# A change to a kernel

A Trainium2 kernel in raw Bass. Each change is traced through the code before it is run; then its result is given, and at the end why.

## The inputs

From the reference program:

~~~python
D_MODEL = 1024
BATCH = 1
SEQ = 256
DEPTH = 2
HEAD_DIM = 64
NSA_HEADS = 8
NSA_GROUPS = 2
CMP_BLOCK = 32
CMP_STRIDE = 16
CMP_HIDDEN = 256
SEL_BLOCK = 64
SEL_TOPK = 8
NSA_WINDOW = 512
SWA_HEADS = 8
SWA_GROUPS = 2
SWA_WINDOW = 128
FOX_HEADS = 8
FOX_GATE_BIAS = 3.0
Q_BLOCK = 128
REL_BUCKETS = 32
REL_MAX_DIST = 128
D_FF = 2816
N_BRANCH = 3
LN_EPS = 1e-5
DN_ALPHA = (2 * DEPTH) ** 0.25
DN_BETA = (8 * DEPTH) ** -0.25
W_A = NSA_HEADS * HEAD_DIM
KV_A = NSA_GROUPS * HEAD_DIM
W_B = SWA_HEADS * HEAD_DIM
KV_B = SWA_GROUPS * HEAD_DIM
W_C = FOX_HEADS * HEAD_DIM
D_IN = W_A + 6 * KV_A + 3 * NSA_HEADS + W_B + 2 * KV_B + 3 * W_C + FOX_HEADS
N_MIXERS = 2
SSD_D_INNER = 2 * D_MODEL
SSD_HEAD_DIM = 64
SSD_N_HEADS = SSD_D_INNER // SSD_HEAD_DIM
SSD_N_GROUPS = 4
SSD_HEADS_PER_GROUP = SSD_N_HEADS // SSD_N_GROUPS
SSD_D_STATE = 128
SSD_D_CONV = 4
SSD_CHUNK = 128
SSD_CONV_DIM = SSD_D_INNER + 2 * SSD_N_GROUPS * SSD_D_STATE
ATT_HEAD_DIM = 64
ROPE_THETA = 500000.0
def setup_inputs(seed=0):
    out = dict(first_inputs(seed))
    for name, value in second_inputs(seed + 1).items():
        if name != "x":
            out[name + "_2"] = value
    return out
def setup_inputs(seed=0):
    import zlib
    import numpy as np
    out = dict(_drawn_inputs(seed))
    spreads = {}
    factors = {'cmp_pe_k': 28.302,
     'cmp_pe_v': 5.167,
     'swa_sinks': 7.675,
     'fox_b_f': 39.64,
     'b_gate': 51.826,
     'ssd_conv_b_2': 3.151,
     'ssd_d_2': 30.103,
     'ssd_norm_w_2': 5.033,
     'moe_b_router_group_2': 18.366,
     'moe_b_router_expert_2': 6.492}
    for name, (base, spread) in spreads.items():
        noise = np.random.default_rng([zlib.crc32(name.encode()), seed]).standard_normal(out[name].shape)
        drawn = base * np.exp(spread * noise) if base else spread * noise
        out[name] = jnp.asarray(drawn.astype(out[name].dtype))
    for name, factor in factors.items():
        out[name] = (out[name] * factor).astype(out[name].dtype)
    return out
~~~

## The kernel

This version passes the check below. Parts that the changes do not touch are left out, as marked.

~~~python
from contextlib import ExitStack, contextmanager
import numpy as np
import concourse.bass as bass
from concourse import mybir
F32 = mybir.dt.float32
F32R = mybir.dt.float32r
I32 = mybir.dt.int32
ALU = mybir.AluOpType
ACT = mybir.ActivationFunctionType
AX = mybir.AxisListType.X
P = 128
D = 1024
# ... lines 13 to 16 left out
HD = 64
SCALE = HD ** -0.5
# ... lines 19 to 42 left out
    def __init__(self, sem, credit=0):
        self.sem = sem
        self.base = credit
        self.issued = credit
    def one(self):
        self.issued += 1
        return 1
    def at(self, n):
        return self.base + n
class Chain:
    def __init__(self, sem):
        self.sem = sem
# ... lines 55 to 59 left out
class WeightStream:
    def __init__(self, ring, landed, used):
# ... lines 62 to 64 left out
        self.used = used
# ... lines 66 to 68 left out
        self.before = []
# ... lines 70 to 94 left out
    def freed(self, pos):
        self.used_total += 1
        self.release[pos] = (self.used, self.used_total)
# ... lines 98 to 100 left out
    def turns(self, source, n):
# ... lines 102 to 110 left out
        for q in range(RING):
            pos = p0 + (n - 1) * TURN + q
            self.last[q] = pos
            self.release[pos] = (self.used, used0 + pos - p0 + 1)
# ... lines 115 to 134 left out
    def add(self, pos, cut, shape, last=False):
# ... lines 136 to 151 left out
        pos, cut, _ = self.all[n]
# ... lines 153 to 159 left out
        pos, cut, _ = self.all[n]
# ... lines 161 to 238 left out
class HeadCounts:
    def __init__(self, c):
        def sem(name):
            return c.counted(f"pairs_{name}")
        self.scores = sem("scores_in_psum")
        self.logits = sem("logits_and_least")
        self.exps = sem("exponentials_and_sums")
        self.probs = sem("probs_scaled")
        self.pt_ps = sem("probs_transposed_in_psum")
        self.probsT = sem("probs_transposed")
        self.out_ps = sem("head_outputs_in_psum")
        self.kept = sem("head_outputs_kept")
# ... lines 251 to 260 left out
class RouterCounts:
    def __init__(self, c):
        self.hi = c.counted("router_upper_part_ready")
        self.split = c.counted("router_parts_ready")
        self.ps = c.counted("router_logits_in_psum")
        self.kept = c.counted("router_logits_kept")
# ... lines 267 to 285 left out
class Core:
    def __init__(self, nc, ctx, a, out):
# ... lines 288 to 292 left out
        def sb(name, shape, dtype=F32):
            return ctx.enter_context(nc.sbuf_tensor(name, shape, dtype))
# ... lines 295 to 309 left out
        self.ps = ctx.enter_context(nc.psum_tensor("ps", [P, 8, 512], F32))
# ... lines 311 to 327 left out
        self.acc = self.counted("first_tokens_accumulated")
# ... lines 329 to 355 left out
        used = ctx.enter_context(nc.semaphore("weights_used"))
        self.stream = WeightStream(self.ring, landed, used)
# ... lines 358 to 414 left out
    nc, a, ps, block = c.nc, c.a, c.ps, c.block
# ... lines 416 to 525 left out
def ffn_stage(c, plan, load_norm, load_first=None):
    ps, s, block = c.ps, c.stream, c.block
# ... lines 528 to 530 left out
    with ExitStack() as scope:
        def sb(name, shape, dtype=F32R):
            return scope.enter_context(c.nc.sbuf_tensor(f"{name}_{c.lent}", shape, dtype))
# ... lines 534 to 545 left out
        def _(pe):
# ... lines 547 to 574 left out
            down(CHUNKS - 1, 1, 0).then_inc(c.acc.sem, c.acc.one())
# ... lines 576 to 609 left out
    done = [(c.acc.sem, c.acc.issued), (c.units.done, U[-1] + 1)]
# ... lines 611 to 619 left out
    nc, ps, block = c.nc, c.ps, c.block
# ... lines 621 to 756 left out
class MixPlan:
    def __init__(self, c, l):
        s, a = c.stream, c.a
        w = a["w_in"][l]
        def pair(c0, i):
            def part(g, h):
                lo, src = (2 * h + g) * HD, c0 + 256 * g + (2 * i + h) * HD
                return (lambda v: cols8(v)[:, :, lo:lo + HD]), w[:, src:src + HD].rearrange("(k p) n -> p k n", p=P)
# ... lines 765 to 782 left out
        def head_pairs(w, r):
            def part(g):
                return (lambda v: rows2(v)[HD * g:HD * g + HD, :, :]), w[4 * HD * g + P * r:4 * HD * g + P * (r + 1), :].rearrange("(k p) n -> p k n", p=HD)
# ... lines 786 to 790 left out
def mix_buffers(c):
# ... lines 792 to 806 left out
    b["vcmp"] = c.take(2 * HD).rearrange("p (g n) -> p g n", g=2)
# ... lines 808 to 832 left out
def mix_projection_stage(c, plan, b, l):
    nc, s, a, ps, block = c.nc, c.stream, c.a, c.ps, c.block
    K = c.proj
# ... lines 836 to 857 left out
    def _(pe):
# ... lines 859 to 874 left out
        def decays():
            pe.wait_ge(K.log_f.sem, K.log_f.at(2))
            for t in range(TT):
                mm = pe.matmul(ps[0:72, 2, 0:S], b["lf"][:, t, :], c.tri[:, t, :], start=(t == 0), stop=(t == 1))
                if t == 0:
                    mm.then_inc(s.used, 4)
# ... lines 881 to 888 left out
        def close_compressed():
# ... lines 890 to 897 left out
            for g in range(2):
                for j in range(2):
                    mm = pe.matmul(ps[:, 2, 64 + g * HD:64 + (g + 1) * HD], b["hidR"][:, j, g, :, :].rearrange("p k n -> p (k n)"),
# ... lines 901 to 978 left out
    def _(dve):
        ch = c.dve_chain
        for g in range(TILES):
# ... lines 982 to 1014 left out
            if g == KV + 2:
                dve.wait_ge(K.log_act.sem, K.log_act.at(1))
                for lo in (0, HD):
                    ins = dve.scalar_tensor_tensor(b["lf"][:, :, lo:lo + 8], b["lt"][:, 0, :, :], 0.0, b["lt"][:, 1, :, :], ALU.min, ALU.subtract)
# ... lines 1019 to 1024 left out
            if g == CLOSE + 1:
                dve.wait_ge(K.cmp_ps.sem, K.cmp_ps.at(3))
                dve.tensor_copy(b["kcT"], ps[:, 2, 0:NC_CMP])
                dve.tensor_copy(b["vcmp"], ps[:, 2, 64:64 + 2 * HD].rearrange("p (g n) -> p g n", g=2)).then_inc(K.cmp_kept.sem, K.cmp_kept.one())
    c.small.issued += 64
    c.next_stage()
class Pair:
    def __init__(self, acc, k, values, bias, first=True, last=True, cmp=False, sink=None, fox=None, gate=None):
        self.acc = acc
# ... lines 1034 to 1042 left out
def mix_pairs(b):
    def grouped(branch):
        return [lambda t, g=g: b["v"][:, branch, t, g * HD:(g + 1) * HD] for g in range(2)]
# ... lines 1046 to 1049 left out
    for i in range(4):
        pairs.append(Pair(8 + i, b["kT"][:, 3 + i, :], [lambda t, h=h: b["vc"][:, t, h * HD:(h + 1) * HD] for h in (2 * i, 2 * i + 1)],
                          (16, 16), fox=(2 * i, 2 * i + 1)))
    return pairs
SLOTS_AT = ((0, S), (S, P))
KEYS_CMP = (NC_CMP, 7)
def heads_stage(c, plan, b, l, load_norm):
    nc, s, ps = c.nc, c.stream, c.ps
    K = c.heads
# ... lines 1059 to 1063 left out
        at, n = SLOTS_AT[slot]
        return tile[:, at:at + n]
    turns = []
    for p in pairs:
        if p.acc not in turns:
            turns.append(p.acc)
    def out_bank(p):
        return 4 + turns.index(p.acc) % 2
    P_ = c.proj
    s.release[plan.out[3]] = (c.acc.sem, c.acc.at(2))
    if True:
# ... lines 1075 to 1079 left out
        def _(pe):
            owed = [0]
            def scores(n):
                p = pairs[n]
                if n >= 1:
                    pe.wait_ge(K.logits.sem, K.logits.at(4 * n))
                for slot in range(2):
                    t = slice((1 - slot) * P, (2 - slot) * P)
                    keys = SLOTS_AT[slot][1]
                    for h in range(2):
                        lo = HD * h
                        m = pe.matmul(part(ps[:, h, :], slot), qT[lo:lo + HD, p.acc, t], p.k[lo:lo + HD, 0:keys],
                                      start=True, stop=p.fox is None)
                    if p.fox is not None:
                        for which in range(2):
                            for h in range(2):
                                r = slice(HD * h, HD * h + 8)
                                one = c.ident[r, HD * h + p.fox[h]:HD * h + p.fox[h] + 1]
                                if which == 0:
                                    m = pe.matmul(part(ps[:, h, :], slot), b["cT"][r, 0, t], one.to_broadcast([8, keys]), start=False, stop=False)
                                else:
                                    m = pe.matmul(part(ps[:, h, :], slot), one.to_broadcast([8, P]), b["cT"][r, 1, 0:keys], start=False, stop=True)
                m.then_inc(K.scores.sem, K.scores.one())
            def cmp_scores():
                for slot in range(2):
                    t = slice((1 - slot) * P, (2 - slot) * P)
                    for i in range(4):
                        for g in range(2):
                            lo = HD * g
                            at = (2 * i + slot) * 16
                            m = pe.matmul(ps[:, 2 + g, at:at + NC_CMP], qT[lo:lo + HD, i, t], b["kcT"][lo:lo + HD, :], start=True, stop=True)
                m.then_inc(K.cmp_scores.sem, K.cmp_scores.one())
            def transposes(n):
                pe.wait_ge(K.probs.sem, K.probs.at(n + 1))
# ... lines 1114 to 1128 left out
            def outputs(n):
                p = pairs[n]
                pe.wait_ge(K.probsT.sem, K.probsT.at(n + 1))
                a = turns.index(p.acc)
                if p.first and a >= 2:
                    pe.wait_ge(K.kept.sem, K.kept.at(a - 1))
                o = ps[:, out_bank(p), 0:S]
                for h in range(2):
                    pe.matmul(o[HD * h:HD * h + HD, :], p.values[h](0), b["pT"][h][:, 0:S], start=p.first, stop=False)
                for h in range(2):
                    m = pe.matmul(o[HD * h:HD * h + HD, P:S], p.values[h](1), b["pT"][h][:, S:384], start=False, stop=p.last and not p.cmp)
                if p.cmp:
                    for g in range(2):
                        r = slice(32 * p.acc, 32 * p.acc + NC_CMP)
                        m = pe.matmul(o[HD * g:HD * g + HD, :], b["vcmp"][r, g, :], b["cmp_pT"][r, g, :], start=False, stop=True)
# ... lines 1144 to 1162 left out
            scores(0)
            cmp_scores()
            for n in range(N):
                if n + 1 < N:
                    scores(n + 1)
# ... lines 1168 to 1175 left out
            for g in range(24):
# ... lines 1177 to 1180 left out
                elif g < 4:
                    pe.wait_ge(K.kept.sem, K.kept.at(12))
# ... lines 1183 to 1187 left out
                for k in range(4):
                    w = rows2(s.slot(plan.br[br][k // 2]))
                    mm = pe.matmul(ps[:, bank, 0:S], w[:, k % 2, f * P:(f + 1) * P], qT[:, 4 * br + k, :], start=(k == 0), stop=(k == 3))
                    if owed[0]:
                        mm.then_inc(s.used, owed[0])
# ... lines 1193 to 1196 left out
            def out_product(r, kk, t, half):
# ... lines 1198 to 1201 left out
                if owed[0]:
                    mm.then_inc(s.used, owed[0])
                    owed[0] = 0
                return mm
            for r in range(3):
# ... lines 1207 to 1211 left out
                mm.then_inc(s.used, 1)
            s.ready(pe, plan.out[3])
            for t in range(TT):
# ... lines 1215 to 1217 left out
                mm.then_inc(c.acc.sem, c.acc.one())
        @block.scalar
        def _(act):
            def exps(n):
                p = pairs[n]
                for h in range(2):
                    for slot in range(2):
                        j = 2 * h + slot
                        sv = part(b["s"][n % 2][h], slot)
                        act.wait_ge(K.logits.sem, K.logits.at(4 * n + j + 1))
                        ins = act.activation(sv, sv, ACT.Exp, bias=b["least"][n % 2][:, j:j + 1], scale=-1.0,
                                             accum_out=b["sums"][n % 2][:, j:j + 1])
                if p.sink is not None:
                    for h in range(2):
                        ins = act.activation(b["es"][0][:, 2 * h:2 * h + 2], b["least"][n % 2][:, 2 * h:2 * h + 2], ACT.Exp,
                                             bias=b["sinks"][:, 0, p.sink[h]:p.sink[h] + 1])
                ins.then_inc(K.exps.sem, K.exps.one())
# ... lines 1235 to 1240 left out
            def probsT(n):
                act.wait_ge(K.pt_ps.sem, K.pt_ps.at(n + 1))
                for h in range(2):
                    ins = act.activation(b["pT"][h], ps[:, 2 + h, 0:384], ACT.Copy)
                ins.then_inc(K.probsT.sem, K.probsT.one())
            exps(0)
# ... lines 1247 to 1250 left out
            for n in range(N):
                if n + 1 < N:
                    exps(n + 1)
# ... lines 1254 to 1256 left out
                probsT(n)
# ... lines 1258 to 1270 left out
        def _(dve):
            ch = c.dve_chain
            def logits(n):
                p = pairs[n]
                dve.wait_ge(K.scores.sem, K.scores.at(n + 1))
                for h in range(2):
                    for slot in range(2):
# ... lines 1278 to 1280 left out
                        dve.tensor_tensor_reduce(part(b["s"][n % 2][h], slot), part(ps[:, h, :], slot), c.E[:, at:at + SLOTS_AT[slot][1]],
                                                 -SCALE, top, ALU.add, ALU.min, b["least"][n % 2][:, j:j + 1]).then_inc(K.logits.sem, K.logits.one())
            def probs(n):
                p = pairs[n]
                least, total, rate = b["least"][n % 2], b["sums"][n % 2], b["rates"][n % 2]
                dve.wait_ge(K.exps.sem, K.exps.at(n + 1))
                if p.sink is not None:
                    ch.link(dve, dve.tensor_tensor(total, total, b["es"][0], ALU.add))
                ch.link(dve, dve.reciprocal(rate, total))
                if p.gate is not None:
                    gv = bass.AP(b["G"].tensor, b["G"].offset + p.gate, [b["G"].ap[0], [12, 2], [24, 2]])
                    r2 = rate.rearrange("p (h s) -> p h s", h=2)
                    ch.link(dve, dve.scalar_tensor_tensor(r2, r2, 1e30, gv, ALU.min, ALU.mult))
                for h in range(2):
                    for slot in range(2):
                        j = 2 * h + slot
                        sv = part(b["s"][n % 2][h], slot)
                        ins = dve.tensor_scalar(sv, sv, rate[:, j:j + 1], None, ALU.mult)
                ins.then_inc(K.probs.sem, K.probs.one())
            def keep(n):
                p = pairs[n]
                if p.last:
                    dve.wait_ge(K.out_ps.sem, K.out_ps.at(n + 1))
                    dve.tensor_copy(qT[:, p.acc, :], ps[:, out_bank(p), 0:S]).then_inc(K.kept.sem, K.kept.one())
# ... lines 1305 to 1337 left out
            logits(0)
            cmp_logits()
            probs(0)
            split = 0
            for n in range(1, N):
                logits(n)
# ... lines 1344 to 1350 left out
                probs(n)
# ... lines 1352 to 1374 left out
    done = [(c.acc.sem, c.acc.at(t + 1)) for t in range(TT)]
# ... lines 1376 to 1409 left out
class SsdCounts:
    def __init__(self, heads, proj):
        self.dt_kept = heads.gate_kept
        self.conv = heads.scores
        self.tap = proj.gf_kept
        self.conv_act = heads.logits
        self.cb_ps = heads.exps
        self.cb = heads.probs
        self.z = heads.pt_ps
        self.z_act = heads.probsT
        self.cs_ps = heads.out_ps
        self.falls = heads.kept
        self.decays = heads.gates
        self.scores = heads.br_ps
# ... lines 1424 to 1437 left out
def ssd_programs(c, plan, load_norm, rounded):
    nc, s, ps, a = c.nc, c.stream, c.ps, c.a
    K = c.ssd
# ... lines 1441 to 1468 left out
    s.release[plan.out[7]] = (c.acc.sem, c.acc.at(2))
    if True:
# ... lines 1471 to 1482 left out
        def _(pe):
# ... lines 1484 to 1506 left out
            def outputs(i):
                pe.wait_ge(K.scores.sem, K.scores.at(i + 1))
# ... lines 1509 to 1511 left out
                for t in range(TT):
                    for e in range(2):
                        d, h = dec[2 * (i % 2) + e], 2 * i + e
                        m = pe.matmul(ps[e * HD:(e + 1) * HD, Y_BANK, t * P:S], xr[:, t, h * HD:(h + 1) * HD],
# ... lines 1516 to 1564 left out
            for r in range(8):
# ... lines 1566 to 1569 left out
                for order in ([(kk, t) for kk in range(2) for t in range(TT)] if r < 7 else [(kk, t) for t in range(TT) for kk in range(2)]):
# ... lines 1571 to 1575 left out
                    if r == 7 and kk == 1:
                        m.then_inc(c.acc.sem, c.acc.one())
                if r < 7:
                    m.then_inc(s.used, 1)
# ... lines 1580 to 1657 left out
        def _(dve):
# ... lines 1659 to 1733 left out
            for i in range(PAIRS):
# ... lines 1735 to 1740 left out
                dve.tensor_tensor(xr[:, :, i * P:(i + 1) * P].rearrange("p t (h d) -> p t h d", h=2),
                                  ps[:, ROWS_BANK, 0:S].rearrange("p (t h d) -> p t h d", t=2, h=2),
                                  spread(dt[:, :, 2 * i:2 * i + 2], HD), ALU.mult).then_inc(K.rows.sem, K.rows.one())
# ... lines 1744 to 1749 left out
                ins.then_inc(K.scores.sem, K.scores.one())
# ... lines 1751 to 1763 left out
    done = [(c.acc.sem, c.acc.at(t + 1)) for t in range(TT)]
# ... lines 1765 to 1798 left out
def moe_programs(c, plan, l, load_norm, rounded):
    nc, s, ps, a = c.nc, c.stream, c.ps, c.a
    K, DN, R = c.packed[l], c.dense[l], c.router
# ... lines 1802 to 1806 left out
    at = [0]
# ... lines 1808 to 1864 left out
    if True:
        block = c.block
        @block.sync
        def _(sp):
            sp.wait_ge(c.x_parts.sem, c.x_parts.at(0))
            s.issue(sp, p0 + TURN)
            with sp.Fori(1, TURNS) as i:
                for q in range(TURN):
                    sp.wait_ge(s.used, i * TURN + (used0 + q - TURN + 1))
# ... lines 1874 to 1877 left out
        def _(pe):
# ... lines 1879 to 1900 left out
            pe.wait_ge(R.kept.sem, R.kept.at(1))
# ... lines 1902 to 1920 left out
            def packed():
# ... lines 1922 to 1925 left out
                def hidden(i):
                    m, e0 = i // 2, i % 2 * PAIR
                    for half in range(2):
                        pe.wait_ge(K.xe, 2 * m + half + 1)
                        for w in range(2):
                            if half == 0 and i:
                                pe.wait_ge(K.y[w], i)
                            for k in range(4):
                                for e in range(2):
# ... lines 1935 to 1939 left out
                                    if k == 3 and q < 7:
                                        mm.then_inc(s.used, 1)
                    mm.then_inc(K.hid_full, 1)
                def scatter(i):
# ... lines 1944 to 1947 left out
                    for half in range(2):
                        pe.wait_ge(K.y[half], i + 1)
                        for t in range(TT):
# ... lines 1951 to 1953 left out
                            if i == TURNS - 1 and half == 1:
                                mm.then_inc(c.acc.sem, 1)
                    if i < TURNS - 1:
                        mm.then_inc(K.scattered, 1)
                def transpose_hidden(i):
                    pe.wait_ge(K.h_full, i + 1)
                    for j in range(4):
                        mm = pe.transpose(ps[:, 6, j * PAIR:(j + 1) * PAIR], every(h, j // 2 * CHUNK + j % 2, 2), c.ident[:, :])
                        if j == 0:
                            mm.then_inc(s.used, 1)
# ... lines 1964 to 1968 left out
                def down(i):
                    pe.wait_ge(K.hT_full, i + 1)
                    pe.wait_ge(K.back, 2 * i + 2)
                    for half in range(2):
                        for kk in range(4):
                            for e in range(2):
# ... lines 1975 to 1979 left out
                                if half == 1 and kk % 2 == 1:
                                    mm.then_inc(s.used, 1)
# ... lines 1982 to 1993 left out
            def dense():
# ... lines 1995 to 2003 left out
                with pe.Fori(0, TURNS) as i:
# ... lines 2005 to 2017 left out
                    for n in range(BODY):
# ... lines 2019 to 2021 left out
                        for kk in range(2):
                            pe.wait_ge(DN.h_full, i * 2 * BODY + 4 + 2 * n + kk + 1)
                            for t in range(TT):
                                for half in range(2):
                                    m = pe.matmul(ps[:, 2 * t + half, :], hid[n][:, kk, t * P:(t + 1) * P],
                                                  w[:, kk, half * 512:(half + 1) * 512], start=False, stop=False)
                                    if n == 0 and kk == 0 and t == 0 and half == 0:
                                        m.then_inc(s.used, 8)
                        if n != 1:
                            m.then_inc(s.used, 2 if n == 2 else 1)
                for b in range(4):
                    m = pe.matmul(ps[:, b, 0:1], c.zeros[0:1, 0:P], c.zeros[0:1, 0:1], start=False, stop=True)
                    if b % 2 == 1:
                        m.then_inc(c.acc.sem, 1)
            branch(pe, packed, dense)
        @block.scalar
        def _(act):
# ... lines 2039 to 2045 left out
            act.activation(lgT[0:36, :], ps[0:36, LOGITS, 0:S], ACT.Copy).then_inc(R.kept.sem, R.kept.one())
# ... lines 2047 to 2057 left out
            def packed():
                for i in range(TURNS):
# ... lines 2060 to 2067 left out
                    for half in range(2):
# ... lines 2069 to 2073 left out
                        else:
                            act.wait_ge(s.used, used0 + TURN * (i + 1))
# ... lines 2076 to 2090 left out
        def _(dve):
# ... lines 2092 to 2116 left out
            dve.sem_inc(s.used, 1)
# ... lines 2118 to 2175 left out
                for i in range(TURNS):
                    if i % 2 == 0 and i < TURNS - 2:
                        dve.wait_ge(K.gathered, i + 2)
                        choose(i // 2 + 1)
                    dve.wait_ge(K.sg_full, i + 1)
                    if i:
                        dve.wait_ge(K.hT_ps, i)
                    dve.tensor_tensor(h, ps[:, 7, :], sgp, ALU.mult).then_inc(K.h_full, 1)
                    dve.wait_ge(K.back_ps, i + 1)
                    if i:
                        dve.wait_ge(K.scattered, i)
                    dve.tensor_scalar(back, ps[:, 7, 0:S], iota[:, SLOTS:SLOTS + 1], None, ALU.is_equal).then_inc(K.back, 1)
                    dve.wait_ge(K.back, 2 * i + 1)
                    dve.tensor_tensor_reduce(junk, back.bitcast(F32), ps[:, 7, S:2 * S], 1.0, 0.0, ALU.mult, ALU.add, gate[:, 0:1]).then_inc(K.back, 1)
                    if i + 1 < TURNS:
                        pick_turn(i + 1)
                    for half in range(2):
                        dve.wait_ge(K.y_hi[half], i + 1)
                        cols = slice(half * 512, (half + 1) * 512)
                        dve.scalar_tensor_tensor(y_parts[1][:, cols], ps[:, 7 - half, :], gate[:, 0:1], y_parts[0][:, cols].bitcast(F32),
                                                 ALU.mult, ALU.subtract).then_inc(K.y[half], 1)
            def dense():
                dve.wait_ge(K.xe, 2)
                dve.memset(sg[0], 0.0).then_inc(DN.h_full, 4)
                dve.memset(upg[0], 0.0).then_inc(DN.up_gated, 2 * BODY)
                dve.wait_ge(DN.xT_ps, 1)
                for t in range(TT):
                    m = dve.tensor_copy(xT[:, :, t * P:(t + 1) * P], ps[:, 4 + 2 * t:6 + 2 * t, :].rearrange("p b (k n) -> p (b k) n", k=4))
                m.then_inc(DN.xT_full, 1)
                with dve.Fori(0, TURNS) as i:
                    dve.wait_ge(DN.gates_landed, i * 16 + 16)
                    for n in range(BODY):
                        for j in range(2):
                            m = 2 * n + j
                            dve.wait_ge(s.used, i * TURN + used0)
                            dve.wait_ge(DN.sg_full, i * 2 * BODY + m + 1)
                            dve.tensor_tensor(upg[m % 2], ps[:, 4 + m % 4, S:2 * S], gates_turn[:, n // 2 * S:(n // 2 + 1) * S],
                                              ALU.mult).then_inc(DN.up_gated, 1)
                            dve.wait_ge(DN.up_gated, i * 2 * BODY + 2 * BODY + m + 1)
                            dve.tensor_tensor(hid[n][:, j, :], upg[m % 2], sg[m % 2], ALU.mult).then_inc(DN.h_full, 1)
            branch(dve, packed, dense)
    done = [(c.acc.sem, c.acc.at(t + 1)) for t in range(TT)]
    c.acc.issued += 2
    c.rows_pending = 0
    c.next_stage()
    return done
class DilatedPlan:
    def __init__(self, c):
        s, a = c.stream, c.a
        w = a["attn_w_qkv_2"][0]
        self.order = []
        for m in range(2):
            self.order += [(kind, g, m) for g in range(3) for kind in "qk"]
            self.order += [("v", g, m) for g in range(3)]
        self.units = []
        for kind, g, m in self.order:
            pos = s.add(col_piece(w, CHUNK * (6 * g + 2 * "qkv".index(kind) + m)))
            self.units.append((depth_units if kind == "v" else column_units)(c, pos))
        self.proj_end = len(s.loads)
        self.out = [(s.direct if r < 1 else s.add)(row_piece(a["attn_w_o_2"][0], r * 2 * P)) for r in range(2)]
        self.end = len(s.loads)
class DilatedCounts:
    def __init__(self, heads, proj):
        self.pieces = proj.kept_act
        self.rot_ps = proj.v_ps
        self.turned = proj.kept_dve
        self.trig = proj.log_f
        self.trig_act = proj.log_act
        self.scores = heads.scores
        self.logits = heads.logits
        self.exps = heads.exps
        self.probs = heads.probs
        self.pt_ps = heads.pt_ps
# ... lines 2249 to 2255 stand in the diff
    c.taken = 0
    c.etaken = 0
    qk = c.take(24 * S).rearrange("p (i n) -> p i n", i=24)
    logit = [[c.take(3 * 384) for _ in range(2)] for _ in range(2)]
    pT = [[c.take(384) for _ in range(2)] for _ in range(2)]
    cosT = c.take(S)
    sinT = c.take(S)
    tmp = c.take(2 * S)
    least = [c.take(4) for _ in range(2)]
    sums = [c.take(4) for _ in range(2)]
    rates = [c.take(4) for _ in range(2)]
    v = c.etake(3 * 2 * 512).rearrange("p (g t n) -> p g t n", g=3, t=2)
    masks = c.etake(3 * 384).rearrange("p (g n) -> p g n", g=3)
    rotm = c.etake(P)
    raw = [c.etake(2 * S) for _ in range(2)]
    pos_i = c.etake(S).bitcast(I32)
    ang = c.etake(S)
    red = tmp[:, 0:S]
    turns = tmp[:, S:2 * S]
    TWO_PI = 2 * np.pi
    C1 = 6.28125
    C2 = float(np.float32(TWO_PI - C1))
    C3 = float(TWO_PI - C1 - C2)
    MAGIC = 12582912.0
    ROT_BANK, OUT_BANK = 5, 4
    turn_of = [p for p, (kind, _, _) in enumerate(plan.order) if kind != "v"]
    def bank(p):
        return ps[:, 6 + p % 2, :]
    def halves(tile):
        return tile.rearrange("p (j n) -> p j n", j=2)
    def twice(table):
        return bass.AP(table.tensor, table.offset, [table.ap[0], [0, 2], [1, S]])
    def tiles(p):
        kind, g, m = plan.order[p]
        i = 8 * g + 4 * (kind == "k") + 2 * m
        return qk[:, i:i + 2, :]
    def logits_of(i, h, slot, g=None):
# ... lines 2293 to 2302 stand in the diff
        block = c.block
        @block.sync
        def _(sp):
            sp.wait_ge(c.x_parts.sem, c.x_parts.at(0))
            for dst, src in ((pos_i, a["positions_2"][0].partition_broadcast(P)), (rotm, a["c_rot"]), (masks, a["c_dilated"])):
                sp.dma_start(dst, src).then_inc(c.small.sem, 16)
            s.issue(sp, plan.end + AHEAD)
        @block.gpsimd
        def _(pool):
            finish_rows(c, pool, plan.units[0][0] + 6)
        @block.tensor
        def _(pe):
            def rotate(r):
                pe.wait_ge(K.pieces.sem, K.pieces.at(turn_of[r] + 1))
                if r == 0:
                    pe.wait_ge(c.small.sem, c.small.at(48))
                else:
                    pe.wait_ge(K.turned.sem, K.turned.at(r))
                pe.matmul(ps[:, ROT_BANK, :], rotm, raw[r % 2], start=True, stop=True).then_inc(K.rot_ps.sem, K.rot_ps.one())
# ... lines 2322 to 2346 stand in the diff
                        m = pe.transpose(ps[:, turned_banks(n)[h], col:col + P], logits_of(i, h, slot, g)[:, key:key + P], c.ident[:, :])
                m.then_inc(K.pt_ps.sem, K.pt_ps.one())
            def outputs(n):
                i, g = n // 3, n % 3
                pe.wait_ge(K.probsT.sem, K.probsT.at(n + 1))
                pe.wait_ge(K.pieces.sem, K.pieces.at(9 * (i // 2) + 7 + g))
                if g == 0 and i:
                    pe.wait_ge(K.kept.sem, K.kept.at(i))
                o = ps[:, OUT_BANK, 0:S]
                for key, cols in ((0, slice(0, S)), (1, slice(P, S))):
                    for h in range(2):
                        hd = slice((2 * i + h) * HD, (2 * i + h + 1) * HD)
                        m = pe.matmul(o[HD * h:HD * h + HD, cols], v[:, g, key, hd], pT[n % 2][h][:, key * S:key * S + (S, P)[key]],
                                      start=(g == 0 and key == 0), stop=(g == 2 and key == 1))
                m.then_inc(K.out_ps.sem, K.out_ps.one())
            def out_rows(t, k):
                if k % 2 == 0:
                    s.ready(pe, plan.out[k // 2])
                wo = rows2(s.slot(plan.out[k // 2]))
                for half in range(2):
                    m = pe.matmul(ps[:, 2 * t + half, :], qk[:, k, t * P:(t + 1) * P], wo[:, k % 2, half * 512:(half + 1) * 512], start=(k == 0), stop=(k == 3))
                return m
# ... lines 2369 to 2377 stand in the diff
                    pe.wait_ge(K.pieces.sem, K.pieces.at(p - 1))
                for j, n in enumerate(units):
                    if plan.order[p][0] == "v":
                        value_unit(c, pe, units, j, bank(p))
                    else:
                        feature_products(c, pe, n, bank(p)[:, j * S:(j + 1) * S], fresh=(p == 0 and j == 0))
                    if j == 0 and p >= 1 and plan.order[p - 1][0] != "v":
# ... lines 2385 to 2410 stand in the diff
            def probsT(n):
                act.wait_ge(K.pt_ps.sem, K.pt_ps.at(n + 1))
                if n >= 2:
                    act.wait_ge(K.out_ps.sem, K.out_ps.at(n - 1))
# ... lines 2415 to 2422 stand in the diff
                for j, n in enumerate(units):
                    c.units.upper(act, n + UNITS)
                    if j == 1:
                        act.wait_ge(c.units.done, n + 1)
                        if kind == "v":
                            dst, src = v[:, g, :, m * CHUNK:(m + 1) * CHUNK], bank(p).rearrange("p (t n) -> p t n", t=2)
                        else:
                            if raws >= 2:
                                act.wait_ge(K.turned.sem, K.turned.at(raws - 1))
                            dst, src = raw[raws % 2], bank(p)
                            raws += 1
                        act.activation(dst, src, ACT.Copy).then_inc(K.pieces.sem, K.pieces.one())
                    if (p, j) == (0, 1):
                        act.wait_ge(K.trig.sem, K.trig.at(2))
                        act.activation(sinT, sinT, ACT.Sin)
                        act.activation(cosT, cosT, ACT.Sin).then_inc(K.trig_act.sem, K.trig_act.one())
                    for w in SLOTS_OF.get((p, j), "").split():
# ... lines 2440 to 2447 stand in the diff
        def _(dve):
            ch = c.dve_chain
            def angles():
                dve.wait_ge(c.small.sem, c.small.at(48))
                dve.wait_ge(c.x_parts.sem, c.x_parts.at(0))
                ch.link(dve, dve.tensor_copy(ang, pos_i))
                ch.link(dve, dve.tensor_scalar(ang, ang, c.tiny[:, 1:2], None, ALU.mult))
            def reduced(out, shift):
                ch.link(dve, dve.tensor_scalar(turns, ang, 1.0 / TWO_PI, shift, ALU.mult, ALU.add))
                ch.link(dve, dve.tensor_scalar(turns, turns, MAGIC, None, ALU.add))
                ch.link(dve, dve.tensor_scalar(turns, turns, MAGIC, None, ALU.subtract))
                ch.link(dve, dve.scalar_tensor_tensor(red, turns, -C1, ang, ALU.mult, ALU.add))
                ch.link(dve, dve.scalar_tensor_tensor(red, turns, -C2, red, ALU.mult, ALU.add))
                ch.link(dve, dve.scalar_tensor_tensor(red, turns, -C3, red, ALU.mult, ALU.add))
                ch.link(dve, dve.tensor_scalar(red, red, shift * TWO_PI, 3.1415925, ALU.add, ALU.min))
                dve.tensor_scalar(out, red, -3.1415925, None, ALU.max).then_inc(K.trig.sem, K.trig.one())
            def turn(r):
                if r == 0:
                    dve.wait_ge(K.trig_act.sem, K.trig_act.at(1))
                else:
                    dve.wait_ge(K.turned.sem, K.turned.at(r))
                out = tiles(turn_of[r])
                dve.wait_ge(K.pieces.sem, K.pieces.at(turn_of[r] + 1))
                dve.tensor_tensor(out, halves(raw[r % 2]), twice(cosT), ALU.mult)
                dve.wait_ge(K.rot_ps.sem, K.rot_ps.at(r + 1))
                ch.link(dve, dve.tensor_tensor(halves(tmp), halves(ps[:, ROT_BANK, :]), twice(sinT), ALU.mult))
                dve.tensor_tensor(out, out, halves(tmp), ALU.add).then_inc(K.turned.sem, K.turned.one())
            def logits(n):
                i, g = n // 3, n % 3
                dve.wait_ge(K.scores.sem, K.scores.at(n + 1))
                if g == 0 and i >= 2:
                    dve.wait_ge(K.pt_ps.sem, K.pt_ps.at(3 * (i - 2) + 3))
                for h in range(2):
# ... lines 2481 to 2490 stand in the diff
                ch.link(dve, dve.reciprocal(rates[i % 2], sums[i % 2]))
                for h in range(2):
                    for slot in range(2):
                        sv = logits_of(i, h, slot)
                        ins = dve.tensor_scalar(sv, sv, rates[i % 2][:, 2 * h + slot:2 * h + slot + 1], None, ALU.mult)
                ins.then_inc(K.probs.sem, K.probs.one())
# ... lines 2497 to 2504 stand in the diff
                    c.units.lower(dve, n + UNITS)
                    if (p, j) == (0, 0):
                        angles()
                        reduced(sinT, 0.0)
                    if (p, j) == (0, 1):
                        reduced(cosT, 0.25)
                    if j == 1 and p >= 1 and plan.order[p - 1][0] != "v":
                        turn(turned)
                        turned += 1
# ... lines 2514 to 2520 stand in the diff
    return done
def build(nc, a, out):
    with ExitStack() as ctx:
        c = Core(nc, ctx, a, out)
        plans = []
        for l in range(DEPTH):
            plans.append((FfnPlan(c, a["ffn1_w1"][l], a["ffn1_w2"][l]), MixPlan(c, l),
                          FfnPlan(c, a["ffn2_w1"][l], a["ffn2_w2"][l])))
        ssd, moe0 = SsdPlan(c), MoePlan(c, 0)
        c.units.limit = len(c.units.all)
        dil, moe1 = DilatedPlan(c), MoePlan(c, 1)
        c.barrier()
        ctx.callback(lambda: c.block_scope.close())
        setup_stage(c)
        for l, (ffn1, mix, ffn2) in enumerate(plans):
            done, lead = ffn_stage(c, ffn1, norm_loader(c, a["ln1_g"][l], a["ln1_b"][l]), load_bias_tiles if l == 0 else None)
            norm_stage(c, 0.5, done, lead=lead)
            if l == 0:
                flip_bias_stage(c)
            done = token_mix(c, mix, l, norm_loader(c, a["ln2_g"][l], a["ln2_b"][l]))
            norm_stage(c, 1.0, done)
            done, lead = ffn_stage(c, ffn2, norm_loader(c, a["ln3_g"][l], a["ln3_b"][l]))
            norm_stage(c, 0.5, done, lead=lead)
        done = ssd_mixer(c, ssd, norm_loader(c, a["ln_g_2"][0, 0], a["ln_b_2"][0, 0]))
        norm_stage(c, 1.0, done)
        done = moe_stage(c, moe0, 0, norm_loader(c, a["ln_g_2"][0, 1], a["ln_b_2"][0, 1]))
        first = c.units.limit
        c.units.limit = len(c.units.all)
        norm_stage(c, 1.0, done, lead=[first, first + 1, first + 2])
        done = dilated_mixer(c, dil, norm_loader(c, a["ln_g_2"][1, 0], a["ln_b_2"][1, 0]))
        norm_stage(c, 1.0, done)
        done = moe_stage(c, moe1, 1, norm_loader(c, a["ln_g_2"][1, 1], a["ln_b_2"][1, 1]))
        norm_stage(c, 1.0, done, last=True)
        return c
def t5_bucket(dist):
    n = np.maximum(dist, 0)
    ratio = np.log(np.maximum(n, 1).astype(np.float32) / np.float32(16)) / np.float32(np.log(128 / 16))
    large = 16 + (ratio * 16).astype(np.int32)
    return np.where(n < 16, n, np.minimum(large, 31))
def constants():
    f = np.float32
    k = {}
    k["c_ident"] = np.eye(P, dtype=f)
    k["c_flip"] = np.eye(P, dtype=f)[::-1].copy()
    dist = 255 - np.arange(512)
    onehot = np.zeros((32, 512), f)
    onehot[t5_bucket(dist), np.arange(512)] = 1
    k["c_onehot"] = onehot * (dist >= 0)
    bmask = np.zeros((16, 512), f)
    bmask[:, dist < 0] = NEG
    bmask[8:, dist >= 128] = NEG
    k["c_bmask"] = bmask
    tok = np.arange(S)
    k["c_tri"] = (tok[:, None] <= tok[None]).astype(f).reshape(TT, P, S).transpose(1, 0, 2).copy()
    d = 128 + np.arange(P)[:, None] - np.arange(384)[None]
    k["c_causal"] = np.where(d[:, 0:S] >= 0, 0, NEG / SCALE).astype(f)
    k["c_dilated"] = np.stack([np.where((d >= 0) & (d % r == 0) & (d <= 128 * r), 0, NEG) for r in (1, 4, 16)], 1).astype(f)
    rot = np.zeros((P, P), f)
    for b in (0, 64):
        for j in range(8):
            rot[b + j + 8, b + j] = -1
            rot[b + j, b + j + 8] = 1
    k["c_rot"] = rot
    inv = (f(500000.0) ** (-np.arange(0, 16, 2, dtype=f) / f(16))).astype(f)
    p = np.arange(P) % 64
    k["c_cols"] = np.stack([(np.arange(P) >= 31).astype(f), np.where(p < 16, inv[p % 8], 0).astype(f)], 1)
    k["c_iota"] = np.concatenate([np.tile(np.arange(SLOTS, dtype=f), (P, 1)), (np.arange(P) % SLOTS)[:, None].astype(f)], 1)
    first = np.concatenate([8 - np.arange(4), 64 - np.arange(32)]).astype(f)
    k["c_first"] = np.tile(first, (P, 1))
    return k
_DIRECT = ["x", "rel_bias", "ln1_g", "ln1_b", "ffn1_w1", "ffn1_w2", "w_in", "cmp_k_w1", "cmp_k_w2", "cmp_v_w1",
           "cmp_v_w2", "swa_sinks", "fox_b_f", "w_br_a", "w_br_b", "w_br_c", "w_gate", "w_out", "ln2_g", "ln2_b",
# ... lines 2593 to 2596 left out
def lay_out(inputs):
# ... lines 2598 to 2602 left out
    arrays["c_norms"] = np.ascontiguousarray(np.stack([np.asarray(r) for r in rows]).reshape(2 * NORMS * KT, P).T)
    arrays["c_bgate"] = np.ascontiguousarray(np.asarray(inputs["b_gate"]).reshape(DEPTH, 24, P).transpose(0, 2, 1))
    cw = np.asarray(inputs["ssd_conv_w_2"])[0].reshape(4, 24, P).transpose(2, 1, 0).reshape(P, 96)
    cbias = np.asarray(inputs["ssd_conv_b_2"])[0].reshape(24, P).T
    nw = np.asarray(inputs["ssd_norm_w_2"])[0].reshape(16, P).T
    dsk = np.repeat(np.asarray(inputs["ssd_d_2"])[0], HD).reshape(16, P).T
# ... lines 2609 to 2621 left out
~~~

## The check

Each version is built for the chip and then run in the instruction-level simulator with its race detector on. The run must end, and the outputs must be finite and agree with the reference within bounds. A version can fail by a data race, a semaphore race, a deadlock, NaN or inf, wrong values, a read of memory that it has not written, or a refusal by the build. The simulator fills memory that was never written with NaN and refuses most reads of bytes that still belong to an earlier tile.

## Change 1, to the kernel above

~~~diff
--- before.py
+++ after.py
@@ -2249,7 +2249,7 @@
         self.probsT = heads.probsT
         self.out_ps = heads.out_ps
         self.kept = heads.kept
-QK_PIECES = 12
+SCORES_ORDER = (0, 3, 1, 4, 2, 5, 6, 9, 7, 10, 8, 11)
 def dilated_mixer(c, plan, load_norm):
     nc, s, ps, a = c.nc, c.stream, c.ps, c.a
     K = c.dilated
@@ -2293,10 +2293,10 @@
         at, n = ((0, S), (3 * S, P))[slot]
         v_ = logit[i % 2][h][:, at:at + 3 * n]
         return v_ if g is None else v_[:, g * n:(g + 1) * n]
-    def score_banks(n):
-        return (2, 3) if n == 7 else (0, 1)
+    def logits_at(n, j):
+        return K.logits.at(4 * SCORES_ORDER.index(n) + j + 1)
     def turned_banks(n):
-        return (6, 7) if n > 6 and n % 2 == 1 else (2, 3)
+        return (6, 7) if n >= 8 and n % 2 == 0 else (2, 3)
     c.small.issued += 48
     s.release[plan.out[1]] = (c.acc.sem, c.acc.at(2))
     if True:
@@ -2322,25 +2322,23 @@
             def scores(n):
                 i, g = n // 3, n % 3
                 pe.wait_ge(K.turned.sem, K.turned.at(6 * (i // 2) + 2 * g + 2))
-                if n >= 1 and n != 7:
-                    pe.wait_ge(K.logits.sem, K.logits.at(4 * (n - 1 if n != 8 else 6) + 4))
-                if n == 7:
-                    pe.wait_ge(K.probsT.sem, K.probsT.at(6))
+                if n:
+                    pe.wait_ge(K.logits.sem, K.logits.at(4 * SCORES_ORDER.index(n)))
                 for slot in range(2):
                     t = slice((1 - slot) * P, (2 - slot) * P)
                     keys = SLOTS_AT[slot][1]
                     at = SLOTS_AT[slot][0]
                     for h in range(2):
                         lo = HD * h
-                        m = pe.matmul(ps[:, score_banks(n)[h], at:at + keys], qk[lo:lo + HD, 8 * g + i, t], qk[lo:lo + HD, 8 * g + 4 + i, 0:keys],
+                        m = pe.matmul(ps[:, h, at:at + keys], qk[lo:lo + HD, 8 * g + i, t], qk[lo:lo + HD, 8 * g + 4 + i, 0:keys],
                                       start=True, stop=True)
                 m.then_inc(K.scores.sem, K.scores.one())
             def transposes(n):
                 i, g = n // 3, n % 3
                 pe.wait_ge(K.probs.sem, K.probs.at(i + 1))
                 if n >= 1:
-                    pe.wait_ge(K.probsT.sem, K.probsT.at(n if n <= 6 else n - 1))
-                if n == 7:
+                    pe.wait_ge(K.probsT.sem, K.probsT.at(n if n <= 7 else n - 1))
+                if n == 8:
                     pe.wait_ge(K.pieces.sem, K.pieces.at(18))
                 for slot, key, col in ((1, 0, 0), (0, 0, P), (0, P, 2 * P)):
                     for h in range(2):
@@ -2369,9 +2367,9 @@
             def steps(*items):
                 for what, n in items:
                     {"S": scores, "T": transposes, "O": outputs}[what](n)
-            SLOTS_OF = {(6, 1): "S0", (7, 0): "S1", (7, 1): "S2", (8, 0): "S3", (8, 1): "S4", (9, 0): "T0 S5", (9, 1): "O0 T1",
-                        (10, 0): "O1 T2", (10, 1): "O2", (11, 0): "T3", (11, 1): "O3 T4", (12, 0): "O4 T5", (12, 1): "O5",
-                        (15, 1): "S6 S7", (16, 0): "S8", (16, 1): "S9", (17, 0): "S10", (17, 1): "S11 T6"}
+            SLOTS_OF = {(3, 0): "S0", (3, 1): "S3", (5, 0): "S1", (5, 1): "S4", (7, 0): "S2", (7, 1): "S5", (9, 0): "T0", (9, 1): "O0 T1",
+                        (10, 0): "O1 T2", (10, 1): "O2 T3", (11, 0): "O3 T4", (11, 1): "O4 T5", (12, 0): "O5", (12, 1): "S6",
+                        (13, 0): "S9", (14, 0): "S7", (14, 1): "S10", (15, 1): "S8", (16, 0): "S11", (17, 0): "T6", (17, 1): "O6 T7"}
             turned = 0
             for p, units in enumerate(plan.units):
                 if p >= 2:
@@ -2385,26 +2383,28 @@
                         rotate(turned)
                         turned += 1
                     steps(*((w[0], int(w[1:])) for w in SLOTS_OF.get((p, j), "").split()))
-            steps(("T", 7), ("O", 6), ("T", 8), ("O", 7), ("O", 8))
             pe.wait_ge(K.logits.sem, K.logits.at(48))
-            for k in range(3):
-                pe.wait_ge(K.kept.sem, K.kept.at(k + 1))
-                out_rows(0, k)
-            steps(("T", 9), ("T", 10), ("O", 9), ("T", 11), ("O", 10), ("O", 11))
+            steps(("T", 8), ("O", 7))
+            pe.wait_ge(K.kept.sem, K.kept.at(2))
+            out_rows(0, 0)
+            steps(("T", 9), ("O", 8))
+            out_rows(0, 1)
+            steps(("T", 10), ("O", 9), ("T", 11), ("O", 10))
+            out_rows(0, 2)
+            steps(("O", 11))
+            out_rows(1, 0)
+            out_rows(1, 1).then_inc(s.used, 1)
             pe.wait_ge(K.kept.sem, K.kept.at(4))
             out_rows(0, 3).then_inc(c.acc.sem, c.acc.one())
-            for k in range(4):
-                m = out_rows(1, k)
-                if k == 1:
-                    m.then_inc(s.used, 1)
-            m.then_inc(c.acc.sem, c.acc.one())
+            out_rows(1, 2)
+            out_rows(1, 3).then_inc(c.acc.sem, c.acc.one())
         @block.scalar
         def _(act):
             def exps(i):
                 for h in range(2):
                     for slot in range(2):
                         j = 2 * h + slot
-                        act.wait_ge(K.logits.sem, K.logits.at(12 * i + 8 + j + 1))
+                        act.wait_ge(K.logits.sem, logits_at(3 * i + 2, j))
                         sv = logits_of(i, h, slot)
                         ins = act.activation(sv, sv, ACT.Exp, bias=least[i % 2][:, j:j + 1], scale=-1.0, accum_out=sums[i % 2][:, j:j + 1])
                 ins.then_inc(K.exps.sem, K.exps.one())
@@ -2415,8 +2415,8 @@
                 for h in range(2):
                     ins = act.activation(pT[n % 2][h], ps[:, turned_banks(n)[h], 0:384], ACT.Copy)
                 ins.then_inc(K.probsT.sem, K.probsT.one())
-            SLOTS_OF = {(8, 0): "E0", (9, 0): "T0", (9, 1): "T1 E1", (10, 0): "T2", (11, 0): "T3", (11, 1): "T4", (12, 0): "T5",
-                        (16, 1): "E2", (17, 1): "T6"}
+            SLOTS_OF = {(7, 1): "E0", (8, 0): "E1", (9, 0): "T0", (9, 1): "T1", (10, 0): "T2", (10, 1): "T3", (11, 0): "T4", (11, 1): "T5",
+                        (16, 0): "E2", (16, 1): "E3", (17, 0): "T6", (17, 1): "T7"}
             raws = 0
             for p, units in enumerate(plan.units):
                 kind, g, m = plan.order[p]
@@ -2440,8 +2440,6 @@
                         {"E": exps, "T": probsT}[w[0]](int(w[1:]))
             act.wait_ge(c.rows.sem, c.rows.issued)
             load_norm(act)
-            probsT(7)
-            exps(3)
             for n in range(8, 12):
                 probsT(n)
         @block.vector
@@ -2481,10 +2479,10 @@
                     for slot in range(2):
                         j = 2 * h + slot
                         if g:
-                            dve.wait_ge(K.logits.sem, K.logits.at(4 * (n - 1) + j + 1))
+                            dve.wait_ge(K.logits.sem, logits_at(n - 1, j))
                         at, keys = SLOTS_AT[slot]
                         top = 3e38 if g == 0 else least[i % 2][:, j:j + 1]
-                        dve.tensor_tensor_reduce(logits_of(i, h, slot, g), ps[:, score_banks(n)[h], at:at + keys], masks[:, g, slot * P:slot * P + keys],
+                        dve.tensor_tensor_reduce(logits_of(i, h, slot, g), ps[:, h, at:at + keys], masks[:, g, slot * P:slot * P + keys],
                                                  -SCALE, top, ALU.add, ALU.min, least[i % 2][:, j:j + 1]).then_inc(K.logits.sem, K.logits.one())
             def probs(i):
                 dve.wait_ge(K.exps.sem, K.exps.at(i + 1))
@@ -2497,8 +2495,9 @@
             def keep(i):
                 dve.wait_ge(K.out_ps.sem, K.out_ps.at(3 * i + 3))
                 dve.tensor_copy(qk[:, i, :], ps[:, OUT_BANK, 0:S]).then_inc(K.kept.sem, K.kept.one())
-            SLOTS_OF = {(6, 1): "L0", (7, 0): "L1", (7, 1): "L2", (8, 0): "L3", (8, 1): "P0 L4", (9, 0): "L5", (10, 0): "P1",
-                        (11, 0): "K0", (12, 1): "K1", (15, 1): "L6 L7", (16, 0): "L8", (16, 1): "L9", (17, 0): "P2 L10", (17, 1): "L11"}
+            SLOTS_OF = {(3, 0): "L0", (3, 1): "L3", (5, 0): "L1", (5, 1): "L4", (7, 0): "L2", (7, 1): "L5", (8, 0): "P0", (8, 1): "P1",
+                        (11, 0): "K0", (12, 0): "K1", (12, 1): "L6", (13, 0): "L9", (14, 0): "L7", (14, 1): "L10", (15, 1): "L8",
+                        (16, 0): "L11", (16, 1): "P2", (17, 0): "P3"}
             turned = 0
             for p, units in enumerate(plan.units):
                 for j, n in enumerate(units):
@@ -2514,7 +2513,6 @@
                     for w in SLOTS_OF.get((p, j), "").split():
                         {"L": logits, "P": probs, "K": keep}[w[0]](int(w[1:]))
             keep(2)
-            probs(3)
             keep(3)
     done = [(c.acc.sem, c.acc.at(t + 1)) for t in range(TT)]
     c.next_stage()
~~~

### Trace

1. The hunks, in order.
- Hunk 1: drops `QK_PIECES`, adds `SCORES_ORDER = (0, 3, 1, 4, 2, 5, 6, 9, 7, 10, 8, 11)`.
- Hunk 2: drops `score_banks`, adds `logits_at(n, j)`; `turned_banks` gives banks 6 and 7 for n = 8, 10 and banks 2 and 3 otherwise.
- Hunk 3: `scores` waits on `K.logits` by its place in `SCORES_ORDER` and always writes banks 0 and 1; `transposes` shifts its `K.probsT` threshold and the `pieces` wait moves to n = 8.
- Hunk 4: a new PE `SLOTS_OF`, with scores 0, 3, 1, 4, 2, 5, 6, 9, 7, 10, 8, 11.
- Hunk 5: a new PE tail mixing transposes, outputs and `out_rows`; `exps` waits through `logits_at`.
- Hunks 6 and 7: a new ACT `SLOTS_OF`; `probsT(7)` and `exps(3)` leave the tail.
- Hunk 8: DVE `logits` waits through `logits_at` for g > 0 and reads banks 0 and 1.
- Hunks 9 and 10: a new DVE `SLOTS_OF`; `probs(3)` leaves the tail.

2. Positions. `DilatedPlan.order` gives p = 0..5 as q0, k0, q1, k1, q2, k2 for m = 0, p = 6..8 as v, p = 9..14 as q/k for m = 1, and p = 15..17 as v. Hence `turn_of` is 0..5, 9..14. `rotate(r)` runs on PE at `(turn_of[r] + 1, 0)` and `turn(r)` on DVE at `(turn_of[r] + 1, 1)`.

3. Are q and k ready for the early scores? S0 and S3 both wait for `turned` at 2, reached by `turn(1)` at DVE (2, 1). S1 and S4 wait for 4, reached by `turn(3)` at DVE (4, 1). S2 and S5 wait for 6, reached by `turn(5)` at DVE (6, 1). S6 and S9 wait for 8, from `turn(7)` at (11, 1), before (12, 1). Each is scheduled after the turn it needs, so the slot placement itself closes.

4. The `K.logits` numbering. Each `logits(n)` makes four increments, and the DVE order is L0, L3, L1, L4, L2, L5, L6, L9, L7, L10, L8, L11, equal to `SCORES_ORDER`. S3 waits for 4, S1 for 8, S4 for 12. `logits_at(2, j)` is 4 * 4 + j + 1 = 17 + j, the right value for E0. `logits_at(0, 0)` for L1 is 1. These agree with the new order and protect banks 0 and 1.

5. The `K.scores` numbering. Does the consumer side follow the new order too? PE does `m.then_inc(K.scores.sem, K.scores.one())` once per `scores(n)`, so S0 brings the count to 1, S3 to 2, S1 to 3, S4 to 4, S2 to 5, S5 to 6. DVE `logits` still begins with the printed, untouched line `dve.wait_ge(K.scores.sem, K.scores.at(n + 1))`. No hunk contains it: hunk 8 starts at `for slot in range(2):`, below it.
- L0 waits for 1, reached after S0.
- L3 waits for 4, but just two scores have been issued by its slot; the fourth is S4.
- L1 would wait for 2, L4 for 5 (it is fourth), L2 for 3 and L5 for 6.
So the threshold belongs to the old order.

6. Can PE reach a count of 4 while DVE stands in L3? DVE at p = 3, j = 1 does `turn(turned)` with turned = 2 and then the slot `"L3"`. `turn(2)` raises `turned` to 3. DVE then stops at L3 until four scores are done.
- PE at (3, 0): `rotate(2)` and S0. At (3, 1): S3, which waits for logits at 4; L0 at DVE (3, 0) supplies this. The count is 2.
- PE at (4, 0): `rotate(3)` waits for `turned` at 3, which is met.
- PE at (5, 0): `rotate(4)` waits for `turned` at 4. That is `turn(3)`, at DVE (4, 1), behind L3 in the DVE program. PE stops, with S1 behind it in `steps`.
Even without that wait, S1 would wait for `turned` at 4 and `logits` at 8, both of which need DVE past L3. S1 and S4 therefore never issue, and the count stays at 2.

7. Could something else raise `K.scores`? Within this stage `K.scores` is `heads.scores`, and `at(n)` is `base + n`. The code that sets `base` between stages is partly left out. The passing version has S0 as the first increment and L0 waiting at `at(1)`, and the number of increments in the stage is twelve both before and after, so the change does not alter the base. `scores` is the only printed incrementer in the mixer. The suspicion of a stale threshold is followed to a cycle: DVE L3 waits for PE S4; PE S4 sits behind `rotate(4)`, which waits for DVE `turn(3)`, which sits behind L3.

8. Could an earlier fault occur before that? Before (3, 1) the only new work is S0 and L0. S0 writes banks 0 and 1, while projections use banks 6 and 7, and `rotate` uses bank 5. L0 reads banks 0 and 1 after `scores` at 1, and `masks` after `small` at 48, waited for by `angles()` in DVE (0, 0). Whether the preceding norm still uses banks 0 and 1 lies in left-out lines; S0 comes after three full positions of products. S3 waits for all four increments of L0 before rewriting the banks. S3 writes banks, not `logit`, and L3 would write `logit[1]`, untouched by L0. No race shows up there.

9. The remaining places, briefly. T8 and T10 use banks 6 and 7 and T8 waits for `pieces` at 18, so the last projection copies have left them. T9 waits for `probsT` at 8, which is T7's copy out of banks 2 and 3; T10 waits for 9, T8's copy out of 6 and 7. `probsT(n)` rewrites `pT[n % 2]` after `out_ps` at n - 1, which is output n - 2. `out_rows(0, 0)` overwrites banks 0 and 1 after `logits` at 48, and reads `qk` tiles 0 and 1 after `kept` at 2. `out_rows(0, 2)` comes after O9, which waits for `kept` at 3. `out_rows(1, 0)` writes banks 2 and 3 after O11, whose wait for `probsT` at 12 covers the copy of T11. These close on their own lines, but lie far past the stop.

10. Weighing. One fault is found, certain on every schedule: `K.scores.at(n + 1)` was left in numeric order while scores now issue in `SCORES_ORDER`. It is met first at L3, the second logits step, where DVE waits for 4 with 2 available and PE waits for DVE. The later out-of-order low thresholds (L1 at 2, L2 at 3) would be too weak only for a run that got past L3, and none does. The forecast is a hang in the dilated mixer, with PE held at `rotate(4)` and DVE in L3.

Verdict before the run: it deadlocks (chance of passing: 3 in 100).

### Result

The version deadlocked.

~~~text
DeadlockException: Deadlock detected!
simulate(): machine quiescent with 20 timeline(s) still parked — deadlock:
  core 0 I-20229: parked on SemWait { wait: SyncWait { sync_type: semaphore, id: 232, ant_name: Some("weight_parts_ready"), wait_mode: sem_ge_imm, wait_value: Some(423), wait_reg: None }, receive_overhead_ns: 0 }
  core 0 I-20567: parked on SemWait { wait: SyncWait { sync_type: semaphore, id: 200, ant_name: Some("mix_tiles_kept_by_vector"), wait_mode: sem_ge_imm, wait_value: Some(12), wait_reg: None }, receive_overhead_ns: 29 }
  core 0 I-21533: parked on SemWait { wait: SyncWait { sync_type: semaphore, id: 233, ant_name: Some("weight_unit_products_done"), wait_mode: sem_ge_imm, wait_value: Some(423), wait_reg: None }, receive_overhead_ns: 8 }
  core 0 I-21792: parked on SemWait { wait: SyncWait { sync_type: semaphore, id: 181, ant_name: Some("pairs_scores_in_psum"), wait_mode: sem_ge_imm, wait_value: Some(60), wait_reg: None }, receive_overhead_ns: 7 }
[cut]
~~~

## Trying a fix

Steps 5 and 6 found it: `pairs_scores_in_psum` at 60 fits L3's `K.scores.at(4)` over a likely base of 56, and `mix_tiles_kept_by_vector` at 12 fits `rotate(4)` over 8. The list is cut. The threshold must follow `SCORES_ORDER`.

~~~diff
--- before.py
+++ after.py
@@ -2473,5 +2473,5 @@
             def logits(n):
                 i, g = n // 3, n % 3
-                dve.wait_ge(K.scores.sem, K.scores.at(n + 1))
+                dve.wait_ge(K.scores.sem, K.scores.at(SCORES_ORDER.index(n) + 1))
                 if g == 0 and i >= 2:
                     dve.wait_ge(K.pt_ps.sem, K.pt_ps.at(3 * (i - 2) + 3))
~~~

L3 now waits for 2, which S3 supplies, so `turn(3)` and `rotate(4)` can follow; L1, L4, L2 and L5 wait for 3 to 6, and the second half likewise. No count changes. Transposes, outputs and keeps close on their printed waits. The remaining risk is left-out code: an earlier user of banks 0 and 1 or of the `logit` bytes, now written from position 3. Chance of passing: 84 in 100.

The patched version passed the check.

The run confirms that the left threshold was the fault and that no second one shows in the simulator; the patched version was not run on a chip. The patch cures it: each `logits(n)` waits for its own score, and the new order stays whole. It gives up nothing, and no other printed wait on `K.scores` in the mixer needs mending. The bases of 56 and 8 stay guesses at left-out lines.

## Why change 1 failed

The rule is in the code: `K.scores` counts finished `scores` calls, so a wait for one score must reach at least that score's place in issue order, unless an earlier wait in the same program already covers it, and a higher count also waits for later scores. In the kernel before the change, scores ran 0 to 11 in order, so `n + 1` was that place. A chip would hang too: the Trainium skill's page on hangs names unsatisfiable semaphore waits as a cause. Not run.

The trace in hindsight. The forecast before the run was right. Steps 5 and 6 decided it, and they hold. Step 9 has a slip far past the stop: `out_rows(0, 0)` reads only `qk` tile 0; tile 1 is read by `out_rows(0, 1)`. Step 8 left banks 0 and 1 to unseen lines of the preceding norm; the pass of the patched version shows no failure there in the simulator. Step 10 is wrong that the thresholds of L1 at 2 and L2 at 3 would be too weak past L3. The waits stand in one DVE program and the count only rises in the stage, so L3's wait for 4 would already cover L1, and L4's wait for 5 would cover L2. They carry the same stale index without a race; in the patched version they are 3 and 5.

To carry over. When a change reorders the issues that raise a counting semaphore, check every wait on that semaphore, including lines just outside the hunks, for an index that still follows the old order.
